# A change to a kernel

A Trainium2 kernel in Tile. Each change is traced through the code before it is run; then its result is given, and at the end why.

## The inputs

From the reference program:

~~~python
D_MODEL = 1024
BATCH = 1
SEQ = 512
DEPTH = 1
CHUNK = 64
ROPE_THETA = 10000.0
RMS_EPS = 1e-6
NEG_INF = -1e30
A_HEADS = 8
A_HEAD_DIM = 64
A_WIDTH = A_HEADS * A_HEAD_DIM
IDX_HEADS = 8
IDX_DIM = 64
IDX_ROPE_DIM = 32
TOPK_MAX = 256
SPARSE_Q_BLOCK = 32
B_HEADS = 8
B_NOPE_DIM = 64
B_ROPE_DIM = 32
B_QK_DIM = B_NOPE_DIM + B_ROPE_DIM
B_V_DIM = 64
B_WIDTH = B_HEADS * B_V_DIM
Q_LORA = 384
KV_LORA = 256
DENSE_Q_BLOCK = 128
D_MIX = A_WIDTH + B_WIDTH
IN_SPLITS = (A_WIDTH, A_WIDTH, A_WIDTH, A_WIDTH, IDX_HEADS * IDX_DIM, IDX_DIM, IDX_HEADS,
             Q_LORA, KV_LORA, B_ROPE_DIM, B_WIDTH)
D_IN = 4 * A_WIDTH + IDX_HEADS * IDX_DIM + IDX_DIM + IDX_HEADS + Q_LORA + KV_LORA + B_ROPE_DIM + B_WIDTH
kernel_name = "hybrid_dsa_mla_parallel_heads"
_drawn_inputs = setup_inputs
def setup_inputs(seed: int = 0) -> dict:
    key = jax.random.key(seed)
    ks = jax.random.split(key, 12)
    f32 = jnp.float32
    def gain(k, n):
        return 1.0 + 0.02 * jax.random.normal(k, (DEPTH, n), f32)
    x = jax.random.normal(ks[0], (BATCH, SEQ, D_MODEL), f32)
    norm_gain = gain(ks[1], D_MODEL)
    w_in = jax.random.normal(ks[2], (DEPTH, D_MODEL, D_IN), f32) * D_MODEL ** -0.5
    a_q_norm = gain(ks[3], A_HEAD_DIM)
    a_k_norm = gain(ks[4], A_HEAD_DIM)
    b_q_latent_norm = gain(ks[5], Q_LORA)
    b_kv_latent_norm = gain(ks[6], KV_LORA)
    w_uq = jax.random.normal(ks[7], (DEPTH, Q_LORA, B_HEADS * B_QK_DIM), f32) * Q_LORA ** -0.5
    w_ukv = jax.random.normal(ks[8], (DEPTH, KV_LORA, B_HEADS * (B_NOPE_DIM + B_V_DIM)), f32) * KV_LORA ** -0.5
    b_q_norm = gain(ks[9], B_QK_DIM)
    b_k_norm = gain(ks[10], B_QK_DIM)
    w_out = jax.random.normal(ks[11], (DEPTH, D_MIX, D_MODEL), f32) * D_MIX ** -0.5
    return {"x": x, "norm_gain": norm_gain, "w_in": w_in, "a_q_norm": a_q_norm,
            "a_k_norm": a_k_norm, "b_q_latent_norm": b_q_latent_norm,
            "b_kv_latent_norm": b_kv_latent_norm, "w_uq": w_uq, "w_ukv": w_ukv,
            "b_q_norm": b_q_norm, "b_k_norm": b_k_norm, "w_out": w_out}
def setup_inputs(seed=0):
    import zlib
    import numpy as np
    out = dict(_drawn_inputs(seed))
    spreads = {}
    factors = {'norm_gain': 6.317,
     'a_q_norm': 8.0,
     'a_k_norm': 8.0,
     'b_q_latent_norm': 8.0,
     'b_kv_latent_norm': 8.0,
     'b_q_norm': 8.0,
     'b_k_norm': 8.0}
    for name, (base, spread) in spreads.items():
        noise = np.random.default_rng([zlib.crc32(name.encode()), seed]).standard_normal(out[name].shape)
        drawn = base * np.exp(spread * noise) if base else spread * noise
        out[name] = __import__('jax').numpy.asarray(drawn.astype(out[name].dtype))
    for name, factor in factors.items():
        out[name] = (out[name] * factor).astype(out[name].dtype)
    return out
~~~

## The kernel

This version passes the check below.

~~~python
from contextlib import ExitStack
import numpy as np
import concourse.bass as bass
import concourse.tile as tile
from concourse import mybir
from concourse._compat import with_exitstack
F32 = mybir.dt.float32
F32R = mybir.dt.float32r
AF = mybir.ActivationFunctionType
OP = mybir.AluOpType
AX = mybir.AxisListType
S = 512
D = 1024
NT = S // 128
EPS = 1e-6
NEG = -1e30
TOPK = 128
COL = {"q_a": 0, "k_a": 512, "v_a": 1024, "g_a": 1536, "q_i": 2048, "k_i": 2560,
       "c_q": 2632, "c_kv": 3016, "k_rope": 3272, "g_b": 3304}
def constants():
    pos = np.arange(S, dtype=np.float32)
    def table(d):
        half = d // 2
        freqs = np.power(10000.0, -np.arange(half) * 2.0 / d).astype(np.float32)
        ang = (pos[:, None] * freqs[None, :]).astype(np.float64)
        c, s = np.cos(ang), np.sin(ang)
        t = np.stack([np.concatenate([c, c], 1), np.concatenate([-s, s], 1)], 1)
        return t.reshape(NT, 128, 2, d).transpose(1, 2, 0, 3).reshape(128, -1).astype(np.float32)
    q = np.arange(128)
    mask = np.where((q[None, :] // 64) <= (q[:, None] // 64), 0.0, NEG).astype(np.float32)
    wide = np.concatenate([np.zeros((128, 384), np.float32), mask], 1)
    freqs = np.power(10000.0, -np.arange(16) * 2.0 / 32).astype(np.float32)
    ang = (pos[None, :] * freqs[:, None]).astype(np.float64)
    c, s = np.cos(ang), np.sin(ang)
    head = np.stack([np.concatenate([c, c, np.ones((32, S))]), np.concatenate([-s, s, np.zeros((32, S))])], 1)
    feat = np.concatenate([head, head]).reshape(128, -1).astype(np.float32)
    return np.ascontiguousarray(
        np.concatenate([table(64), table(32), np.eye(128, dtype=np.float32), wide, feat], 1))
AHEAD = 8
BANKS = {"mm": 3, "tr": 2, "sc": 2, "pv": 1}
LAG_KI = 7500
LAG_SMALL = 2500
LAG_QI = 3000
LAG_SCALE = 4200
LAG_QA = 6800
LAG_KA = 10500
KEEP_SMALL = 1
KEEP_QI = 5
KEEP_GATE = 9
KEEP_QK = 9
KEEP_LATENT = 9
KEEP_EXP = 4
KEEP_UP = 4
WARM = 11
QI_SKEW = 1.99
QI_BANK = "mm", "mm", "tr", "sc"
QI_POOL = True
TK = (2, 5, 5, 13, 12, 6)
I0, I1, I2 = 9, 5, 20
B0, B1, B2, B3, B4 = 9, 84, 23, 11, 7
F0 = 6
A0, A1, OA = 2, 62, 18
W_A = (3, 2, 2)
STEPS_B = [("q", 0, 3), ("t", 1, 2), ("q", 0, 2), ("v", -2, 0), ("p", -1, 0), ("q", 0, 1), ("v", -2, 1),
           ("t", 1, 1), ("q", 0, 0), ("p", -1, 1), ("t", 1, 0), ("p", -1, 2)]
STEPS_A = [("q", 0, 3), ("q", 0, 2), ("v", -2, 0), ("v", -2, 1), ("q", 0, 1), ("p", -1, 1), ("p", -1, 0),
           ("q", 0, 0), ("p", -1, 2)]
DRAIN_B = [("p", 0, 2), ("v", -1, 0), ("p", 0, 0), ("v", -1, 1), ("p", 0, 1), ("v", 0, 0), ("v", 0, 1)]
DRAIN_A = [("v", -1, 0), ("p", 0, 0), ("v", -1, 1), ("p", 0, 1), ("v", 0, 0), ("p", 0, 2), ("v", 0, 1)]
TURN_BANK = ("pv", "tr", "tr")
PT_BANK_B = ("tr", "mm", "tr")
PT_BANK_A = ("mm", "tr", "tr")
Z_POOL_B, Z_POOL_A = (1, 3), (3, 0)
@with_exitstack
def layer(ctx: ExitStack, tc: tile.TileContext, x, norm_gain, w_in, a_q_norm, a_k_norm, b_q_latent,
          b_kv_latent, w_uq, w_ukv, b_q_norm, b_k_norm, w_out, cst, out):
    nc = tc.nc
    P = ctx.enter_context(tc.tile_pool(name="sb", bufs=1))
    PS = ctx.enter_context(tc.tile_pool(name="ps", bufs=1, space=bass.MemoryType.PSUM))
    ctx.enter_context(tc.manual_schedule(engines={mybir.EngineType.PE}))
    E = lambda e: nc.gpsimd if e == "P" else nc.vector
    BUFS = {"tmp": 5, "sml": 12, "b8": 4, "qk8": 4, "V": 2, "gm": 11, "bq": 2, "pt2": 4, "pt1": 4, "wst": 3, "wh": 9,
            "wl": 9, "z0": 2, "z1": 2, "z2": 2, "z3": 2, "m8": 4}
    def sb(tag, shape, dt=F32, name=None):
        return P.tile(list(shape), dt, name=name or tag, tag=tag, bufs=BUFS[tag])
    def tmp(shape=(128, 512)):
        return sb("tmp", shape)
    def small(n):
        return sb("sml", (128, n))
    def psum(tag):
        return PS.tile([128, 512], F32, name=tag, tag=tag, bufs=BANKS[tag])
    def f32(ap):
        return ap.bitcast(F32)
    def rows(ap, n):
        return bass.AP(tensor=ap.tensor, offset=ap.offset, ap=[[0, 128], [1, n]])
    def tok(t):
        return slice(t * 128, t * 128 + 128)
    clock = [0.0]
    waiting = []
    def matmul(o, l, r, start, stop):
        nc.tensor.matmul(o, l, r, start=start, stop=stop)
        clock[0] += max(r.shape[-1], 128) * 0.417
    def transpose(o, i, idn):
        nc.tensor.transpose(o, i, idn)
        clock[0] += 107.0
    def later(ns, fn, served=False):
        waiting.append((clock[0] + ns, len(waiting), fn, served))
    def serve(served=True):
        due = [w for w in waiting if w[0] <= clock[0] and w[3] == served]
        if due:
            w = min(due, key=lambda e: e[:2])
            waiting.remove(w)
            w[2]()
        return due
    def tick():
        while serve(False):
            pass
    def settle():
        while waiting:
            w = min(waiting, key=lambda e: e[:2])
            waiting.remove(w)
            w[2]()
    def run(g):
        for _ in g:
            tick()
    def take(g, n):
        for _ in range(n):
            if next(g, None) is None:
                return
            yield 1
    def weave(*streams):
        live = [[g, n, 0] for g, n in streams]
        while live:
            s = min(live, key=lambda e: e[2] / e[1])
            if next(s[0], None) is None:
                live.remove(s)
            s[2] += 1
            tick()
    def low(g, offset):
        while True:
            with tc.high_priority(offset=-offset):
                if next(g, None) is None:
                    return
            yield 1
    def mm3(o, lh, ll, rh, rl, first, last):
        matmul(o, lh, rh, first, False)
        matmul(o, lh, rl, False, False)
        matmul(o, ll, rh, False, last)
    def mm3w(o, lh, ll, rh, rl, first, last):
        matmul(o, lh, rh, first, False)
        matmul(o, ll, rh, False, False)
        matmul(o, lh, rl, False, last)
    def mm2(o, l, rh, rl, first, last):
        matmul(o, l, rh, first, False)
        matmul(o, l, rl, False, last)
    xv = x.rearrange("(t p) d -> p t d", p=128)
    xin = [sb("qk8", (128, 2, D), name=f"xin{i}") for i in range(2)]
    ident = P.tile([128, 128], F32, name="ident")
    grow = sb("z0", (128, 128), name="grow")
    wst = sb("qk8", (128, 8, 104), name="smw")
    wv = w_in.rearrange("(k p) c -> p k c", p=128)
    SWH, SWL = sb("V", (128, 8, 104), F32R, "swh"), sb("V", (128, 8, 104), F32R, "swl")
    for t in range(NT):
        nc.sync.dma_start(xin[t // 2][:, t % 2], xv[:, t])
    for a in range(0, 8, 4):
        ks = slice(a, a + 4)
        nc.sync.dma_start(wst[:, ks, 72:104], wv[:, ks, 3272:3304])
        nc.sync.dma_start(wst[:, ks, 0:72], wv[:, ks, 2560:2632])
    nc.gpsimd.memset(ident, 1.0)
    nc.gpsimd.affine_select(ident, ident, pattern=[[-1, 128]], compare_op=OP.is_equal, fill=0.0, base=0, channel_multiplier=1)
    nhalf = P.tile([128, 8], F32, name="nhalf")
    nc.gpsimd.memset(nhalf, -0.5)
    epsc = P.tile([128, 1], F32, name="epsc")
    nc.gpsimd.memset(epsc, EPS)
    def rsqrt(dst, src):
        return nc.gpsimd.tensor_tensor(dst, src, nhalf[:, :src.shape[-1]], op=OP.pow)
    copies, subs, dsubs, used = [], [], [], [0]
    def after(v, u):
        tc.add_manual_dep(v.ins, u.ins.name, mybir.DependencyInfo(
            mybir.DependencyClass.NoSync, mybir.DependencyReason.DATA), reason="order")
    def chain(*ins):
        for v, u in zip(ins[1:], ins):
            after(v, u)
    zero = sb("pt2", (128, 512), name="zero")
    nc.vector.memset(zero, 0.0)
    warm = psum("tr")
    for _ in range(WARM):
        matmul(warm, zero[:, 0:128].bitcast(F32R), zero.bitcast(F32R), True, True)
    turns = [sb("pt2", (128, S), name=f"turns{i}") for i in range(2)]
    reach = sb("z1", (128, 256), name="reach")
    nc.scalar.dma_start(reach[0:16, 0:16], x.rearrange("(p r) d -> p r d", r=16)[16:32, 0, 0:16])
    wake = P.tile([128, 1], F32, name="wake")
    wake_ = nc.scalar.activation(wake, epsc, AF.Square)
    for d in (nc.scalar.dma_start(grow[0:8], norm_gain.rearrange("(k p) -> k p", p=128)),
              nc.scalar.dma_start(grow[8:11], b_q_latent.rearrange("(k p) -> k p", p=128)),
              nc.scalar.dma_start(grow[11:13], b_kv_latent.rearrange("(k p) -> k p", p=128))):
        after(d, wake_)
    def first(ins, m):
        for c in copies[used[0] + 1 + m:]:
            after(c, ins)
    plan, where, done = [], {}, []
    IN = {"q_a": 0, "k_a": 512, "v_a": 1024, "g_a": 1536, "q_i": 2048, "g_b": 3304}
    def weight(name, eng="P", high="A"):
        part = None
        if "/" in name:
            name, part = name.split("/")
        if name in IN:
            w, k0, k1, c, n = w_in, 0, 8, IN[name], 512
        elif name == "c_q":
            w, k0, k1, c, n = w_in, 0, 8, 2632, 384
        elif name == "c_kv":
            w, k0, k1, c, n = w_in, 0, 8, 3016, 256
        elif name[:3] == "ukv":
            w, k0, k1, c, n = w_ukv, 0, 2, 512 * int(name[3]), 512
        elif name[:2] == "uq":
            w, k0, k1, c, n = w_uq, 0, 3, 384 * int(name[2]), 384
        else:
            k0, k1 = {"ob": (4, 8), "oa": (0, 3), "oz": (3, 4)}[name[:2]]
            w, c, n = w_out, 512 * int(name[2]), 512
        ks = list(range(k0, k1))
        if part:
            a, b = part.split(":")
            ks = ks[int(a):int(b)]
        for i, k in enumerate(ks):
            where[name, k - k0] = len(plan)
            plan.append((w, k, c, n, eng[i % len(eng)], high[i % len(high)]))
    def chunk(w, k, c, n, eng, he):
        st = sb("gm" if len(done) < 8 else "wst", (128, n), name="wst")
        nc.sync.dma_start(st, w[k * 128:(k + 1) * 128, c:c + n])
        h = sb("wh", (128, n), F32R)
        l = sb("wl", (128, n), F32R)
        if he == "A":
            copies.append(nc.scalar.copy(h, st))
        else:
            E(he).tensor_copy(h, st)
        i = E(eng).tensor_tensor(l, st, f32(h), op=OP.subtract)
        (subs if eng == "P" else dsubs).append(i)
        return h, l
    def wt(name, i):
        j = where[name, i]
        used[0] = max(used[0], j)
        while len(done) < min(len(plan), j + AHEAD):
            done.append(chunk(*plan[len(done)]))
        return done[j]
    weight("q_i", "PPPD")
    weight("c_kv", "P")
    weight("c_q", "PD")
    for n in ("g_b/0:2", "ukv0", "g_b/2:3", "uq0", "g_b/3:5", "ukv1", "g_b/5:6", "uq1", "g_b/6:8"):
        weight(n, "P")
    for n in ("g_a", "q_a", "k_a", "v_a", "ob0", "ob1", "oa0", "oa1", "oz0", "oz1"):
        weight(n, *{'oa1': ('PPPD', 'AD'), 'oz1': ('PPPD',)}.get(n, "P"))
    def tok_jobs(name, nk, lh, ll, n, tiles, use, c=0, mm3=mm3):
        def job(t):
            def step(a, k):
                h, l = wt(name, k)
                mm3(a[:, :n], lh(k)[:, tok(t)], ll(k)[:, tok(t)], h[:, c:c + n], l[:, c:c + n], k == 0, k == nk - 1)
            return nk, step, lambda a: use(t, a)
        return [job(t) for t in tiles]
    def feat_jobs(name, nk, rh, rl, tiles, use):
        def job(c, m):
            def step(a, k):
                h, l = name(k) if callable(name) else wt(name, k)
                mm3(a[:m], h[:, c:c + m], l[:, c:c + m], rh(k), rl(k), k == 0, k == nk - 1)
            return nk, step, lambda a: use((c, m), a)
        return [job(c, m) for c, m in tiles]
    def stream(jobs, group=2, banks=("mm",), skew=True):
        order, start = [], 0
        for i, (nk, _, _) in enumerate(jobs):
            s = start if skew else start - start % nk
            order += [(s + k, i, k) for k in range(nk)]
            start += nk / group if skew in (True, False) else skew
        acc = {}
        for _, i, k in sorted(order):
            nk, step, use = jobs[i]
            if k == 0:
                acc[i] = psum(banks[i % len(banks)])
            step(acc[i], k)
            if k == nk - 1:
                use(acc.pop(i))
            yield 1
    gains = P.tile([128, 13], F32, name="gains")
    XH = [sb("b8", (128, 4, S), F32R, f"xh{i}") for i in range(2)]
    XL = [sb("b8", (128, 4, S), F32R, f"xl{i}") for i in range(2)]
    def xh(k):
        return XH[k // 4][:, k % 4]
    def xl(k):
        return XL[k // 4][:, k % 4]
    SQ, TTR, POW, SCL = {}, {}, {}, {}
    for t in range(NT):
        xt = xin[t // 2][:, t % 2]
        r = small(4)
        sq = tmp(), tmp()
        SQ[t] = nc.scalar.activation(sq[0], xt[:, 0:512], AF.Square, scale=D ** -0.5, accum_out=r[:, 0:1])
        TTR[t] = nc.vector.tensor_tensor_reduce(sq[1], xt[:, 512:], xt[:, 512:], 1.0 / D, EPS, OP.mult, OP.add, r[:, 1:2])
        POW[t] = nc.gpsimd.tensor_tensor(r[:, 2:3], r[:, 0:1], r[:, 1:2], op=OP.add), rsqrt(r[:, 3:4], r[:, 2:3])
        SCL[t] = []
        for xs in (xt[:, 0:512], xt[:, 512:]) if t in (0, 3) else (xt,):
            e = nc.gpsimd if t == 3 else nc.vector
            if t == 3:
                SCL[t].append(e.tensor_scalar(xs, xs, r[:, 3:4], 0.0, op0=OP.mult, op1=OP.add))
            else:
                SCL[t].append(e.tensor_scalar(xs, xs, r[:, 3:4], None, op0=OP.mult))
    xb, XA, XD = {}, {}, {}
    def x_turn(t):
        hf = t // 2
        if t % 2 == 0:
            xb[hf] = [psum(b) for b in (("mm", "mm", "mm", "pv"), ("tr", "tr", "sc", "sc"))[hf]]
        for k in range(8):
            c = (k % 2) * 256 + (t % 2) * 128
            transpose(xb[hf][k // 2][:, c:c + 128], xin[hf][:, t % 2, k * 128:k * 128 + 128], ident)
        parts = lambda k: [xb[hf][k // 2][:, (k % 2) * 256:(k % 2) * 256 + 256]] + [
            f(k)[:, hf * 256:hf * 256 + 256] for f in (xh, xl)]
        for b in range(0, 8 if t % 2 else 0, 2):
            for k in (b, b + 1):
                p, h, l = parts(k)
                XA[hf, k] = nc.scalar.activation(h, p, AF.Copy, scale=gains[:, k:k + 1])
            for k in (b, b + 1):
                p, h, l = parts(k)
                XD[hf, k] = nc.vector.scalar_tensor_tensor(l, p, gains[:, k:k + 1], f32(h), op0=OP.mult, op1=OP.subtract)
    cs32 = P.tile([128, 2, NT, 32], F32, name="cs32")
    wide = P.tile([128, 512], F32, name="wide")
    gb = P.tile([128, 2, 96], F32, name="gb")
    ga = P.tile([128, 2, 64], F32, name="ga")
    def table(dst, raw, g, d):
        h = d // 2
        after(nc.gpsimd.tensor_tensor(dst[:, 0], raw[:, 0], g[:, None, :].to_broadcast([128, NT, d]), op=OP.mult), SINE[-1])
        for a, b in ((0, h), (h, 0)):
            after(nc.gpsimd.tensor_tensor(dst[:, 1, :, a:a + h], raw[:, 1, :, a:a + h],
                                          g[:, None, b:b + h].to_broadcast([128, NT, h]), op=OP.mult), SINE[-1])
    TB = [P.tile([128, 2, NT, 32], F32, name=f"tb{i}") for i in range(2)]
    TA = [P.tile([128, 2, NT, 64], F32, name=f"ta{i}") for i in range(2)]
    gcol = P.tile([128, 3], F32, name="gcol")
    def tables():
        raw = tmp((128, 2, NT, 64))
        nc.sync.dma_start(raw, cst[:, 0:512])
        for i in range(2):
            table(TB[i], cs32, gb[:, i, 64:96], 32)
        nc.gpsimd.memset(gcol[:, 0:1], 1.0)
        nc.gpsimd.tensor_tensor(gcol[0:64, 0:1], gcol[0:64, 1:2], gcol[0:64, 2:3], op=OP.mult)
        for i in range(2):
            table(TA[i], raw, ga[:, i], 64)
    def halves(ap):
        return ap.rearrange("p h (s d) -> p h s d", s=2)
    def rope_mul(m1, m2, src, tab, t, heads, d):
        h = d // 2
        nc.vector.tensor_tensor(
            halves(m2), halves(src)[:, :, ::-1, :],
            tab[:, 1, t].rearrange("p (s d) -> p s d", s=2)[:, None].to_broadcast([128, heads, 2, h]), op=OP.mult)
        nc.vector.tensor_tensor(m1, src, tab[:, 0, t][:, None, :].to_broadcast([128, heads, d]), op=OP.mult)
    def split(h, l, p):
        return nc.scalar.copy(h, p), nc.vector.tensor_tensor(l, p, f32(h), op=OP.subtract)
    sm = P.tile([128, NT, 40], F32, name="sm")
    HALF = slice(0, 64), slice(64, 128)
    KIH = sb("z3", (128, S), F32R, "kih")
    KIL = sb("z3", (128, S), F32R, "kil")
    QSUM, SINE = [], []
    def use_small(_, a):
        st, m = tmp(), tmp()
        first(nc.scalar.copy(st[64:104], a[64:104]), KEEP_SMALL)
        w = sb("bq", (64, S))
        nc.vector.stream_shuffle(w, a[0:64], [(i + 16) % 32 for i in range(32)])
        nc.vector.tensor_tensor(a[0:64], a[0:64], turns[0][0:64], op=OP.mult)
        nc.gpsimd.tensor_tensor(w, w, turns[1][0:64], op=OP.mult)
        nc.vector.tensor_tensor(a[0:64], a[0:64], w, op=OP.add)
        for u in range(2):
            nc.scalar.copy(KIH[HALF[u]], a[0:64])
        for u in range(2):
            kil = nc.vector.tensor_tensor(KIL[HALF[u]], a[0:64], f32(KIH[0:64]), op=OP.subtract)
        def turn():
            p = psum("tr")
            for t in range(NT):
                transpose(p[:, t * 40:t * 40 + 40], st[64:104, tok(t)], ident[64:104, 64:104])
            p3 = p[:, :160].rearrange("p (t c) -> p t c", t=NT)
            nc.scalar.copy(sm, p3)
            nc.scalar.activation(sm[:, :, 0:8], sm[:, :, 0:8], AF.Copy, scale=512 ** -0.5)
        later(LAG_SMALL, turn)
    dve = [None]
    cq, ckv, cqs, ckvs = [], [], [], []
    def latent(a, gcol, hl, sqs, tag):
        h = sb(tag, (128, S), F32R, "lath")
        l = sb(tag, (128, S), F32R, "latl")
        sq = tmp()
        g = gains[:, gcol + len(hl):gcol + len(hl) + 1]
        e = nc.scalar.activation(h, a, AF.Copy, scale=g)
        first(e, KEEP_LATENT)
        after(nc.scalar.activation(sq, a, AF.Square), e)
        dve[0] = nc.vector.scalar_tensor_tensor(l, a, g, f32(h), op0=OP.mult, op1=OP.subtract).ins
        if sqs:
            nc.gpsimd.tensor_tensor(sqs[0], sqs[0], sq, op=OP.add)
        else:
            sqs.append(sq)
        hl.append((h, l))
    def lat_q(_, a):
        latent(a, 8, cq, cqs, "gm")
    def lat_kv(_, a):
        latent(a, 11, ckv, ckvs, "pt2")
    def qi_jobs():
        def job(g):
            def step(a, k):
                h, l = wt("q_i", k)
                mm3(a[:, :384], h[:, tok(g)], l[:, tok(g)], xh(k)[:, 128:], xl(k)[:, 128:], k == 0, k == 7)
            return 8, step, lambda a: use_qi(g, a)
        return [job(g) for g in range(4)]
    x_turn(0)
    gp = psum("sc")
    transpose(gp[:, :13], grow[:13], ident[:13, :13])
    gains_ = nc.scalar.copy(gains, gp[:, :13])
    x_turn(1)
    x_turn(2)
    sm_acc = psum("mm")
    def small_step(hf, k):
        c = slice(hf * 256, hf * 256 + 256)
        matmul(sm_acc[:104, c], SWH[:, k], xh(k)[:, c], hf == 0 and k == 0, False)
        matmul(sm_acc[:104, c], SWH[:, k], xl(k)[:, c], False, False)
    SWA, SWD = [], []
    for a in range(0, 8, 4):
        ks = slice(a, a + 4)
        SWA.append((nc.gpsimd.tensor_copy if a else nc.scalar.copy)(SWH[:, ks], wst[:, ks]))
    for k in range(4):
        small_step(0, k)
    x_turn(3)
    for k in range(4, 8):
        small_step(0, k)
    for a in range(0, 8, 4):
        ks = slice(a, a + 4)
        SWD.append(nc.vector.tensor_tensor(SWL[:, ks], wst[:, ks], f32(SWH[:, ks]), op=OP.subtract))
    qi_ = stream(qi_jobs(), 4, QI_BANK, QI_SKEW)
    for i, ks in enumerate(((0,), (1,), (2, 3), (4, 5), (6, 7))):
        for k in ks:
            small_step(1, k)
        run(take(qi_, i // 2 + 1))
        if i == 0:
            xa, xd = [[f[hf, k] for hf in range(2) for k in range(8)] for f in (XA, XD)]
            chain(wake_, SQ[0], SQ[1], SQ[2], gains_, *xa[:2], SQ[3], SWA[0], *xa[2:8], copies[0],
                  *xa[8:10], copies[1], *xa[10:12], copies[2], *xa[12:], copies[3], copies[4])
            chain(TTR[0], TTR[1], *SCL[0], *SCL[1], TTR[2], TTR[3], xd[0], *SCL[2], *xd[1:], dsubs[0], *SWD)
            chain(*POW[0], *POW[1], *POW[2], *POW[3], *SCL[3], SWA[1], *subs[:3])
        if i == 2:
            nc.sync.dma_start(cs32, cst[:, 512:768])
            for i in range(2):
                nc.sync.dma_start(turns[i], cst[:, 1408 + i * S:1408 + i * S + S])
    for k in range(8):
        matmul(sm_acc[:104], SWL[:, k], xh(k), False, k == 7)
    nc.sync.dma_start(wide, cst[:, 896:1408])
    for i, (b, a) in enumerate(((b_q_norm, a_q_norm), (b_k_norm, a_k_norm))):
        nc.sync.dma_start(gcol[0:64, 1 + i:2 + i], b[0:64].rearrange("(p o) -> p o", o=1))
        nc.sync.dma_start(gb[:, i], rows(b, 96))
        nc.sync.dma_start(ga[:, i], rows(a, 64))
    use_small(None, sm_acc)
    HALF = slice(0, 64), slice(64, 128)
    QI = [sb("qk8", (128, 4, 384), F32R, f"qi{u}") for u in range(2)]
    def use_qi(g, a):
        w = sb("bq", (128, 384))
        p = a[:, :384]
        nc.vector.stream_shuffle(w, p, [(i + 16) % 32 for i in range(32)])
        nc.vector.tensor_tensor(p, p, turns[0][:, 128:], op=OP.mult)
        sine = (nc.gpsimd if QI_POOL else nc.vector).tensor_tensor(w, w, turns[1][:, 128:], op=OP.mult)
        SINE.append(sine)
        QSUM.append(nc.vector.tensor_tensor(p, p, w, op=OP.add))
        for u in range(2):
            nc.scalar.copy(QI[u][HALF[u], g], p[HALF[u]])
        for u in range(2):
            nc.vector.tensor_tensor(QI[u][HALF[1 - u], g], p[HALF[u]], f32(QI[u][HALF[u], g]), op=OP.subtract)
    run(qi_)
    with tc.issue_after(subs[-1].ins):
        tables()
    masks = {0: wide[:, 384:512]}
    ACC = {t: P.tile([128, (t + 1) * 128], F32, name=f"acc{t}") for t in (1, 2, 3)}
    def index():
        for t in (3, 2, 1):
            n = (t + 1) * 128
            acc = masks[t] = ACC[t]
            for h in range(8):
                u = h % 2
                p = psum(("sc", "tr")[h % 2])
                matmul(p[:, :n], QI[u][:, h // 2, tok(t - 1)], KIH[:, :n], True, False)
                matmul(p[:, :n], QI[u][:, h // 2, tok(t - 1)], KIL[:, :n], False, True)
                r = p
                nc.scalar.activation(r[:, :n], p[:, :n], AF.Relu)
                w = sm[:, t, h:h + 1]
                if h == 0:
                    nc.vector.scalar_tensor_tensor(acc, r[:, :n], w, wide[:, 512 - n:], op0=OP.mult, op1=OP.add)
                else:
                    dve[0] = nc.vector.scalar_tensor_tensor(acc, r[:, :n], w, acc, op0=OP.mult, op1=OP.add).ins
                yield 1
    MR, MR_KEY = [], 40
    def topk():
        for _ in range(TOPK // 8):
            for t in (3, 2, 1):
                with tc.issue_after(dve[0]):
                    m = sb("m8", (128, 8))
                    nc.vector.max(m, masks[t])
                    MR.append(nc.vector.match_replace(masks[t], m, masks[t], -3e38))
                    dve[0] = MR[-1].ins
                yield 1
        for t in (1, 2, 3):
            nc.vector.tensor_scalar(masks[t], masks[t], -2e38, NEG, op0=OP.is_gt, op1=OP.mult)
    ix = index()
    lkv = stream(feat_jobs("c_kv", 8, xh, xl, [(0, 128), (128, 128)], lat_kv), 2, ("mm", "pv"), 3)
    lq = stream(feat_jobs("c_q", 8, xh, xl, [(0, 128), (128, 128), (256, 128)], lat_q), 3, ("mm",), True)
    run(take(lkv, I0))
    weave((lkv, 16 - I0), (take(ix, I1), I1))
    weave((take(lq, I2), I2), (ix, 24 - I1))
    tk = topk()
    rl = P.tile([128, 8], F32, name="rl")
    rlx = P.tile([128, 16], F32, name="rlx")
    kr = P.tile([128, NT, 32], F32, name="kr")
    kb = P.tile([128, NT], F32, name="kb")
    t8 = P.tile([128, 16], F32, name="t8")
    def latent_scales():
        for i, (s, n) in ((1, (ckvs[0], 256)), (0, (cqs[0], 384))):
            p = psum("tr")
            for t in range(NT):
                transpose(p[:, tok(t)], s[:, tok(t)], ident)
            c = slice(8 + 4 * i, 12 + 4 * i)
            if i:
                nc.vector.tensor_reduce(t8[:, c], p.rearrange("p (t c) -> p t c", t=NT), axis=AX.X, op=OP.add)
            else:
                m = tmp()
                for t in range(NT):
                    nc.scalar.activation(m[:, tok(t)], p[:, tok(t)], AF.Copy, accum_out=t8[:, 8 + t:9 + t])
            nc.vector.tensor_scalar(t8[:, 4 * i:4 * i + 4], t8[:, c], 1.0 / n, EPS, op0=OP.mult, op1=OP.add)
        rsqrt(rl, t8[:, 0:8])
        nc.scalar.activation(rlx[:, 0:4], rl[:, 0:4], AF.Copy, scale=96 ** -0.5)
        nc.scalar.activation(rlx[:, 8:12], rl[:, 4:8], AF.Copy, scale=0.5)
        nc.scalar.activation(rlx[:, 12:16], rl[:, 0:4], AF.Copy, scale=-(96 ** -0.5))
    weave((lq, 24 - I2), (take(tk, TK[0]), TK[0]))
    gA, gB = [], []
    def gate_jobs(name, res):
        def use(_, a):
            g = sb("gm", (128, S), name="gate")
            first(nc.scalar.activation(g, a, AF.Tanh, scale=0.5), KEEP_GATE)
            dve[0] = nc.vector.scalar_tensor_tensor(g, g, 1.0, a, op0=OP.add, op1=OP.mult).ins
            res.append(g)
        return feat_jobs(name, 8, xh, xl, [(i * 128, 128) for i in range(4)], use)
    gb_ = stream(gate_jobs("g_b", gB), 4, ("pv", "mm", "mm", "mm"), 0.35)
    later(LAG_SCALE, latent_scales)
    weave((take(gb_, 8), 8), (take(tk, TK[1]), TK[1]))
    settle()
    sq = tmp((128, 2, NT, 32))
    ssr = small(4)
    src = sm[:, :, 8:40]
    nc.scalar.activation(sq[:, 0], src, AF.Square)
    nc.vector.tensor_reduce(ssr, sq[:, 0], axis=AX.X, op=OP.add)
    nc.vector.tensor_scalar(kb, ssr, 1.0 / 96, EPS, op0=OP.mult, op1=OP.add)
    nc.vector.tensor_tensor(kr, src, TB[1][:, 0], op=OP.mult)
    nc.vector.tensor_tensor(halves(sq[:, 1]), halves(src)[:, :, ::-1, :], halves(TB[1][:, 1]), op=OP.mult)
    nc.vector.tensor_tensor(kr, kr, sq[:, 1], op=OP.add)
    nc.gpsimd.tensor_tensor(rlx[:, 4:8], t8[:, 4:8], rl[:, 4:8], op=OP.mult)
    nc.gpsimd.tensor_tensor(kb, kb, t8[:, 4:8], op=OP.mult)
    nc.gpsimd.tensor_tensor(kr, kr, rlx[:, 4:8][:, :, None].to_broadcast([128, NT, 32]), op=OP.mult)
    KST, VB, QST = {}, {}, {}
    nqb = P.tile([128, NT, 8], F32, name="nqb")
    def up_kv(hf):
        K = KST[hf] = sb("qk8", (128, NT, 4, 96), name="kst")
        V = VB[hf] = sb("V", (128, NT, 4, 128), F32R, "vb")
        def use(t, a):
            a3 = a.rearrange("p (h d) -> p h d", h=4)
            sq = tmp((128, 4, 64))
            r = small(8)
            first(nc.scalar.activation(sq, a3[:, :, 0:64], AF.Square, scale=96 ** -0.5), KEEP_UP)
            first(nc.scalar.activation(V[:, t, :, 0:64], a3[:, :, 64:128], AF.Copy, scale=rlx[:, 8 + t:9 + t]), KEEP_UP)
            nc.vector.tensor_reduce(r[:, 0:4], sq, axis=AX.X, op=OP.add)
            nc.scalar.activation(r[:, 0:4], r[:, 0:4], AF.Identity, bias=kb[:, t:t + 1])
            nc.vector.scalar_tensor_tensor(V[:, t, :, 64:128], a3[:, :, 64:128], rlx[:, 8 + t:9 + t],
                                           f32(V[:, t, :, 0:64]), op0=OP.mult, op1=OP.subtract)
            rsqrt(r[:, 4:8], r[:, 0:4])
            nc.gpsimd.tensor_tensor(K[:, t, :, 64:96], kr[:, t][:, None, :].to_broadcast([128, 4, 32]),
                                    r[:, 4:8][:, :, None].to_broadcast([128, 4, 32]), op=OP.mult)
            nc.vector.tensor_tensor(K[:, t, :, 0:64], a3[:, :, 0:64],
                                    r[:, 4:8][:, :, None].to_broadcast([128, 4, 64]), op=OP.mult)
        yield from stream(tok_jobs(f"ukv{hf}", 2, lambda k: ckv[k][0], lambda k: ckv[k][1], 512, range(NT), use), 1, ("sc", "tr"))
    def up_q(hf):
        Q = QST[hf] = sb("qk8", (128, NT, 4, 96), name="qst")
        def use(t, a):
            a3 = a[:, :384].rearrange("p (h d) -> p h d", h=4)
            sq = tmp((128, 4, 96))
            r = small(8)
            m = tmp((128, 4, 32))
            first(nc.scalar.activation(sq, a3, AF.Square, scale=rlx[:, t:t + 1]), KEEP_UP)
            first(nc.scalar.copy(Q[:, t, :, 0:64], a3[:, :, 0:64]), KEEP_UP)
            rope_mul(Q[:, t, :, 64:96], m, a3[:, :, 64:96], TB[0], t, 4, 32)
            nc.vector.tensor_reduce(r[:, 0:4], sq, axis=AX.X, op=OP.add)
            nc.scalar.activation(r[:, 0:4], r[:, 0:4], AF.Identity, bias=epsc)
            rsqrt(r[:, 4:8], r[:, 0:4])
            nc.scalar.activation(nqb[:, t, hf * 4:hf * 4 + 4], r[:, 4:8], AF.Copy, scale=rlx[:, 12 + t:13 + t])
            nc.gpsimd.tensor_tensor(Q[:, t, :, 64:96], Q[:, t, :, 64:96], m, op=OP.add)
        yield from stream(tok_jobs(f"uq{hf}", 3, lambda k: cq[k][0], lambda k: cq[k][1], 384, range(NT), use), 1, ("sc", "tr"))
    def up(hf):
        yield from up_kv(hf)
        yield from up_q(hf)
    weave((up(0), 20), (take(gb_, 12), 12), (take(tk, TK[2]), TK[2]))
    weave((up(1), 20), (gb_, 12), (take(tk, TK[3]), TK[3]))
    PTB = [[(0, 0), (0, 1), (0, 2), (0, 3)], [(1, 1), (1, 2), (1, 3), (3, 3)], [(2, 2), (2, 3)]]
    def attention(heads, turn, score, mask, nq, V, gate, finish):
        Z, PT, OV, R = {}, {}, {}, {}
        SP, END, ZM = {}, {}, {}
        def qk(h, t):
            n = (t + 1) * 128
            sc = psum("sc")
            score(h, t, sc[:, :n], n)
            z = Z[h, t] = sb(f"z{t}", (128, n))
            if t % 2:
                R[h] = small(6)
            r, i = R[h], t % 2
            m = nc.vector.tensor_tensor_reduce(z, sc[:, :n], mask(t), nq(h, t), 3e38, OP.add, OP.min, r[:, i:i + 1])
            dve[0], ZM[h, t] = m.ins, m
            e = nc.scalar.activation(z, z, AF.Exp, bias=r[:, i:i + 1], scale=-1.0, accum_out=r[:, 2 + i:3 + i])
            if not turn:
                first(e, KEEP_EXP)
            if not turn and h == 1 and t >= 2:
                after(e, END[0][1])
                if t == 2:
                    after(m, END[0][0])
                    after(ZM[h, 3], m)
            elif not turn and h > 1 and t == 3:
                after(m, SP[h - 2, 0][1])
                if h == 7:
                    for v, u in zip((m, e), END[6]):
                        after(v, u)
            elif not turn and h == 6 and t in (1, 2):
                after(m, SP[h - 2, 2][1] if t == 2 else OV[h - 2, 1])
            if not turn and h and t == 0:
                after(e, SP[h - 1, 0][0])
            if turn and (h, t) == (0, 2):
                after(KSP[1], m)
            if not turn and (h, t) == (0, 0):
                after(VLOW[-1], m)
            if not turn and t == 1:
                after(END[h][0], m)
            if i:
                return
            END[h] = [nc.vector.reciprocal(r[:, 4:6], r[:, 2:4])]
            for u in (t + 1, t):
                z, w = Z[h, u], r[:, 4 + u % 2:5 + u % 2]
                if u in (Z_POOL_B if turn else Z_POOL_A):
                    nc.gpsimd.tensor_scalar(z, z, w, 0.0, op0=OP.mult, op1=OP.add)
                else:
                    END[h].append(nc.scalar.activation(z, z, AF.Copy, scale=w))
        def pt(h, b):
            p = psum((PT_BANK_B if turn else PT_BANK_A)[b])
            n = len(PTB[b]) * 128
            for i, (j, t) in enumerate(PTB[b]):
                transpose(p[:, tok(i)], Z[h, t][:, tok(j)], ident)
            tag = "pt2" if n == 512 else "pt1"
            ph, pl = sb(tag, (128, n), F32R, "ph"), sb(tag, (128, n), F32R, "pl")
            SP[h, b] = split(ph, pl, p[:, :n])
            if not turn:
                first(SP[h, b][0], KEEP_EXP)
            if not turn and b == 2:
                for v, u in zip(SP[h, 2], SP[h, 0]):
                    after(v, u)
                if h == 6:
                    ADD["pl"] = SP[h, 2][1]
                    if ("oa", 0, 0) in ADD:
                        after(ADD["oa", 0, 0], ADD["pl"])
            PT[h, b] = ph, pl
            if turn and b == 1 and h > 1:
                serve()
        def pv(h, part):
            v = [V(h, j) for j in range(NT)]
            if part == 0:
                OV[h] = psum("pv")
                mm2(OV[h], v[0], *PT[h, 0], True, False)
                return
            o = OV[h]
            h1, l1 = PT[h, 1]
            mm2(o[:, 128:], v[1], h1[:, :384], l1[:, :384], False, False)
            mm2(o[:, 256:], v[2], *PT[h, 2], False, False)
            mm2(o[:, 384:], v[3], h1[:, 384:], l1[:, 384:], False, True)
            if h % 2 == 0:
                OV["ov"] = tmp()
            ov = OV["ov"]
            d, s = (slice(0, 64), slice(64, 128)) if h % 2 == 0 else (slice(64, 128), slice(0, 64))
            nc.scalar.copy(ov[d], o[s])
            OV[h, 1] = nc.vector.tensor_tensor(ov[d], o[d], ov[d], op=OP.add)
            if h % 2:
                eng = nc.vector if not turn and h == n - 1 else (nc.vector if turn else nc.gpsimd)
                eng.tensor_tensor(ov, ov, gate(h // 2), op=OP.mult)
                mh, ml = finish(h // 2)
                nc.scalar.copy(mh, ov)
                (nc.vector if h == 5 else eng).tensor_tensor(ml, ov, f32(mh), op=OP.subtract)
        a, n = heads[0], heads[-1] + 1
        fns = dict(q=qk, t=turn, v=pv, p=pt)
        def ops(i):
            for f, d, x in STEPS_B if turn else STEPS_A:
                yield fns[f], i + d, x
        def drain():
            h = n - 1
            for f, d, x in DRAIN_B if turn else DRAIN_A:
                yield fns[f], h + d, x
        for i in range(a, n + 1):
            for f, h, x in ops(i) if i < n else drain():
                if a <= h < n:
                    f(h, x)
                    yield 1
    BT, A, KSP = {}, {}, {}
    KL = P.tile([128, 4, S], F32R, name="kl")
    def turn_b(h, w):
        src, ts = (KST, range(NT)) if w == 2 else (QST, (2 * w, 2 * w + 1))
        n = len(ts) * 128
        p = psum(TURN_BANK[w])
        for i, t in enumerate(ts):
            transpose(p[:96, tok(i)], src[h // 4][:, t, h % 4], ident)
        if w == 2:
            assert not A.get("k_a")
            hl = KL.rearrange("p g c -> p (g c)")[:96, h % 2 * 1024:h % 2 * 1024 + 1024].rearrange("p (u c) -> p u c", u=2)
        else:
            hl = sb("bq", (96, 2, n), F32R, "bhl")
        if w == 2:
            KSP[h] = split(hl[:, 0], hl[:, 1], p[:96, :n])[1]
        else:
            nc.scalar.activation(hl[:, 0], p[:96, :n], AF.Copy, scale=gcol[:96, 0:1])
            nc.vector.scalar_tensor_tensor(hl[:, 1], p[:96, :n], gcol[:96, 0:1], f32(hl[:, 0]), op0=OP.mult, op1=OP.subtract)
        BT[h, w] = hl[:, 0], hl[:, 1]
    def score_b(h, t, o, n):
        (qh, ql), (kh, kl) = BT[h, t // 2], BT[h, 2]
        mm3(o, qh[:, tok(t % 2)], ql[:, tok(t % 2)], kh[:, :n], kl[:, :n], True, True)
    MB, ADD = {}, {}
    def finish_b(p):
        if p == 3:
            MB[p] = [sb("bq", (128, S), F32R, x) for x in ("mbh", "mbl")]
        else:
            MB[p] = [sb("gm", (128, S), F32R, x) for x in ("mbh", "mbl")]
        return MB[p]
    att_b = attention(range(8), turn_b, score_b, lambda t: wide[:, 512 - (t + 1) * 128:], lambda h, t: nqb[:, t, h:h + 1],
                      lambda h, j: VB[h // 4][:, j, h % 4], lambda p: gB[p], finish_b)
    DUP = lambda b, a, e=nc.sync: e.dma_start(f32(b), f32(a))
    nqa = P.tile([128, NT, 8], F32, name="nqa")
    def proj(name, tab):
        def use(t, a):
            q, m = tmp((128, 8, 64)), tmp((128, 8, 64))
            r = small(16)
            a3 = a.rearrange("p (h d) -> p h d", h=8)
            first(nc.scalar.activation(m, a3, AF.Square, scale=0.125), KEEP_QK)
            nc.vector.tensor_reduce(r[:, 0:8], m, axis=AX.X, op=OP.add)
            c = q if name == "q_a" else a3
            rope_mul(c, m, a3, tab, t, 8, 64)
            nc.scalar.activation(r[:, 0:8], r[:, 0:8], AF.Identity, bias=epsc)
            rsqrt(r[:, 8:16], r[:, 0:8])
            sum_ = (nc.gpsimd if name == "q_a" else nc.vector).tensor_tensor(q, c, m, op=OP.add)
            if name == "k_a" and t == NT - 1:
                after(MR[MR_KEY], sum_)
            if name == "q_a":
                nc.scalar.activation(nqa[:, t], r[:, 8:16], AF.Copy, scale=-0.125)
            else:
                dve[0] = nc.vector.tensor_tensor(q, q, r[:, 8:16][:, :, None].to_broadcast([128, 8, 64]), op=OP.mult).ins
            def turn():
                p = psum("sc" if name == "q_a" else "tr")
                q2 = q.rearrange("p h d -> p (h d)")
                for i in range(4):
                    transpose(p[:, tok(i)], q2[:, tok(i)], ident)
                if name not in A:
                    A[name] = [sb("qk8", (128, 4, S), F32R, f"{name}{u}") for u in range(2)]
                hi = q2.bitcast(F32R)
                lo = sb("tmp", (128, 512), F32R, "qlo") if name == "q_a" else None
                nc.scalar.copy(hi, p)
                l3 = lo.rearrange("p (h c) -> p h c", h=4) if lo is not None else KL[:, :, tok(t)]
                h3 = hi.rearrange("p (h c) -> p h c", h=4)
                nc.vector.tensor_tensor(l3, p.rearrange("p (h c) -> p h c", h=4), f32(h3), op=OP.subtract)
                for u in range(2):
                    a, b = [A[name][u][HALF[v], :, tok(t)] for v in (u, 1 - u)]
                    if name == "q_a":
                        DUP(a, h3[HALF[u]])
                        DUP(b, l3[HALF[u]])
                    else:
                        DUP(a, h3[HALF[u]], nc.scalar if u else nc.sync)
                        DUP(b, h3[HALF[u]], nc.scalar if u else nc.sync)
            later(LAG_QA if name == 'q_a' else LAG_KA, turn, name == "q_a")
        return tok_jobs(name, 8, xh, xl, 512, range(NT), use)
    VA, VLOW = {}, []
    def proj_v():
        def use(t, a):
            a3 = a.rearrange("p (h d) -> p h d", h=8)
            if t % 2 == 0:
                VA[t // 2] = sb("V", (128, 2, 8, 128), F32R, "va")
            v = VA[t // 2][:, t % 2]
            nc.scalar.activation(v[:, :, 0:64], a3, AF.Copy, scale=0.5)
            VLOW.append(nc.vector.scalar_tensor_tensor(v[:, :, 64:128], a3, 0.5, f32(v[:, :, 0:64]),
                                                       op0=OP.mult, op1=OP.subtract))
            dve[0] = VLOW[-1].ins
        return tok_jobs("v_a", 8, xh, xl, 512, range(NT), use)
    fb = stream(gate_jobs("g_a", gA) + proj("q_a", TA[0]) + proj("k_a", TA[1]) + proj_v(), skew=True)
    for i, w in enumerate((2, 1, 0)):
        run(take(fb, W_A[i]))
        turn_b(0, w)
    run(take(fb, 8 - sum(W_A)))
    weave((take(att_b, B0), B0), (take(fb, F0), F0))
    weave((take(att_b, B1 - B0), B1 - B0), (take(fb, 56 - F0), 56 - F0), (take(tk, TK[4]), TK[4]))
    weave((att_b, 100 - B1), (take(fb, B2), B2))
    waiting[:] = [w[:3] + (False,) for w in waiting]
    weave((take(fb, 40 - B2 - 8 + B3), 32 - B2 + B3), (take(tk, TK[5]), TK[5]))
    weave((take(fb, 32 - B3 - B4), 32 - B3 - B4), (tk, 48 - sum(TK)))
    MAH = sb("b8", (128, 4, S), F32R, "mah")
    MAL = sb("b8", (128, 4, S), F32R, "mal")
    QZ = [sb("tmp", (128, S), F32R, "qz") for _ in range(2)]
    def fill_qz(h):
        g, u = h // 2, h % 2
        DUP(QZ[u][HALF[u]], A["q_a"][u][HALF[u], g])
    for u in range(2):
        nc.gpsimd.memset(f32(QZ[u][HALF[1 - u]]), 0.0)
        fill_qz(u)
    def score_a(h, t, o, n):
        g, u = h // 2, h % 2
        matmul(o, A["q_a"][u][:, g, tok(t)], A["k_a"][u][:, g, :n], True, False)
        matmul(o, QZ[u][:, tok(t)], KL[:, g, :n], False, True)
        if t == 2 and 0 < h < 7:
            fill_qz(h + 1)
    att_a = attention(range(8), None, score_a, lambda t: masks[t], lambda h, t: nqa[:, t, h:h + 1],
                      lambda h, j: VA[j // 2][:, j % 2, h], lambda p: gA[p], lambda p: (MAH[:, p], MAL[:, p]))
    OB = [sb("b8", (128, NT, 512), name="ob") for _ in range(2)]
    ov_ = out.rearrange("(t p) d -> p t d", p=128)
    loads = [(c, t) for c in range(2) for t in range(NT)]
    def load():
        for c, t in loads[:1]:
            nc.sync.dma_start(OB[c][:, t], xv[:, t, c * 512:c * 512 + 512])
            del loads[0]
    load()
    load()
    def out_part(name, nk, mh, ml, last=False):
        jobs = []
        def job(c, t, a, n):
            def use(t, p):
                o = OB[c][:, t, a:a + n]
                ADD[name, c, t] = nc.vector.tensor_tensor(o, p[:, :n], o, op=OP.add)
                if (name, c, t) == ("oa", 0, 0) and "pl" in ADD:
                    after(ADD[name, c, t], ADD["pl"])
                load()
                if last:
                    (nc.scalar if (t + a // 256) % 2 else nc.sync).dma_start(ov_[:, t, c * 512 + a:c * 512 + a + n], o)
            return tok_jobs(f"{name}{c}", nk, mh, ml, n, [t], use, a)
        for c in range(2):
            for t in range(NT):
                if last and c == 1 and t == NT - 1:
                    jobs += job(c, t, 0, 256) + job(c, t, 256, 256)
                else:
                    jobs += job(c, t, 0, 512)
        yield from stream(jobs, skew=False)
    weave((fb, B4), (take(att_a, A0), A0))
    weave((take(att_a, A1 - A0), A1 - A0), (out_part("ob", 4, lambda k: MB[k][0], lambda k: MB[k][1]), 32))
    weave((att_a, 72 - A1), (out_part("oa", 3, lambda k: MAH[:, k], lambda k: MAL[:, k]), OA))
    run(out_part("oz", 1, lambda k: MAH[:, 3], lambda k: MAL[:, 3], True))
_INS = ["x", "norm_gain", "w_in", "a_q_norm", "a_k_norm", "b_q_latent_norm", "b_kv_latent_norm", "w_uq", "w_ukv",
        "b_q_norm", "b_k_norm", "w_out"]
def kernel(**inputs):
    import concourse.bacc as _bacc
    from concourse.bass_utils import run_bass_kernel_spmd as _run
    nc = _bacc.Bacc("TRN2", target_bir_lowering=False, num_devices=1)
    arrays, args = {}, []
    for name in _INS:
        a = np.ascontiguousarray(inputs[name])[0]
        arrays[f"in_{name}"] = a
        args.append(nc.dram_tensor(f"in_{name}", a.shape, mybir.dt.from_np(a.dtype), kind="ExternalInput").ap())
    c = constants()
    arrays["cst"] = c
    args.append(nc.dram_tensor("cst", c.shape, mybir.dt.from_np(c.dtype), kind="ExternalInput").ap())
    args.append(nc.dram_tensor("out", (S, D), F32, kind="ExternalOutput").ap())
    with tile.TileContext(nc, schedule_with_timeline_sim=True) as tc:
        layer(tc, *args)
    r = _run(nc, [arrays], core_ids=[0])
    return r.results[0]["out"].reshape(1, S, D)
~~~

## The check

Each version is built for the chip and then run in the instruction-level simulator with its race detector on. The run must end, and the outputs must be finite and agree with the reference within bounds. A version can fail by a data race, a semaphore race, a deadlock, NaN or inf, wrong values, a read of memory that it has not written, or a refusal by the build. The simulator fills memory that was never written with NaN and refuses most reads of bytes that still belong to an earlier tile. Tile gives a tile its slot at its first write; tiles of one tag take their slots in the order in which the code first writes them, while other ready work may be reordered; a deadlock over slots is found when the kernel is built.

## Change 1, to the kernel above

~~~diff
--- before.py
+++ after.py
@@ -53,10 +53,10 @@
 KEEP_UP = 4
 WARM = 11
 QI_SKEW = 1.99
-QI_BANK = "mm", "mm", "tr", "sc"
+QI_BANK = "tr", "sc", "pv", "mm"
 QI_POOL = True
 TK = (2, 5, 5, 13, 12, 6)
-I0, I1, I2 = 9, 5, 20
+I0, I2 = 4, 18
 B0, B1, B2, B3, B4 = 9, 84, 23, 11, 7
 F0 = 6
 A0, A1, OA = 2, 62, 18
@@ -186,7 +186,6 @@
     warm = psum("tr")
     for _ in range(WARM):
         matmul(warm, zero[:, 0:128].bitcast(F32R), zero.bitcast(F32R), True, True)
-    turns = [sb("pt2", (128, S), name=f"turns{i}") for i in range(2)]
     reach = sb("z1", (128, 256), name="reach")
     nc.scalar.dma_start(reach[0:16, 0:16], x.rearrange("(p r) d -> p r d", r=16)[16:32, 0, 0:16])
     wake = P.tile([128, 1], F32, name="wake")
@@ -242,8 +241,8 @@
         while len(done) < min(len(plan), j + AHEAD):
             done.append(chunk(*plan[len(done)]))
         return done[j]
+    weight("c_kv", "P")
     weight("q_i", "PPPD")
-    weight("c_kv", "P")
     weight("c_q", "PD")
     for n in ("g_b/0:2", "ukv0", "g_b/2:3", "uq0", "g_b/3:5", "ukv1", "g_b/5:6", "uq1", "g_b/6:8"):
         weight(n, "P")
@@ -294,9 +293,9 @@
         TTR[t] = nc.vector.tensor_tensor_reduce(sq[1], xt[:, 512:], xt[:, 512:], 1.0 / D, EPS, OP.mult, OP.add, r[:, 1:2])
         POW[t] = nc.gpsimd.tensor_tensor(r[:, 2:3], r[:, 0:1], r[:, 1:2], op=OP.add), rsqrt(r[:, 3:4], r[:, 2:3])
         SCL[t] = []
-        for xs in (xt[:, 0:512], xt[:, 512:]) if t in (0, 3) else (xt,):
-            e = nc.gpsimd if t == 3 else nc.vector
-            if t == 3:
+        for xs in (xt[:, 0:512], xt[:, 512:]) if t in (0, 2) else (xt,):
+            e = nc.gpsimd if t == 2 else nc.vector
+            if t == 2:
                 SCL[t].append(e.tensor_scalar(xs, xs, r[:, 3:4], 0.0, op0=OP.mult, op1=OP.add))
             else:
                 SCL[t].append(e.tensor_scalar(xs, xs, r[:, 3:4], None, op0=OP.mult))
@@ -408,39 +407,52 @@
     x_turn(1)
     x_turn(2)
     sm_acc = psum("mm")
+    kv_acc = [psum("mm") for _ in range(2)]
     def small_step(hf, k):
         c = slice(hf * 256, hf * 256 + 256)
         matmul(sm_acc[:104, c], SWH[:, k], xh(k)[:, c], hf == 0 and k == 0, False)
         matmul(sm_acc[:104, c], SWH[:, k], xl(k)[:, c], False, False)
+    def kv_step(hf, j, k):
+        c, m = slice(hf * 256, hf * 256 + 256), slice(j * 128, j * 128 + 128)
+        h, l = wt("c_kv", k)
+        mm3(kv_acc[j][:, c], h[:, m], l[:, m], xh(k)[:, c], xl(k)[:, c], hf == 0 and k == 0, hf == 1 and k == 7)
     SWA, SWD = [], []
     for a in range(0, 8, 4):
         ks = slice(a, a + 4)
-        SWA.append((nc.gpsimd.tensor_copy if a else nc.scalar.copy)(SWH[:, ks], wst[:, ks]))
-    for k in range(4):
-        small_step(0, k)
-    x_turn(3)
-    for k in range(4, 8):
-        small_step(0, k)
+        SWA.append(nc.gpsimd.tensor_copy(SWH[:, ks], wst[:, ks]))
+    def hf0(seq):
+        for e in seq.split():
+            if e[0] == "s":
+                small_step(0, int(e[1]))
+            elif e[0] == "k":
+                kv_step(0, int(e[1]), int(e[2]))
+            else:
+                x_turn(3)
+    hf0("s0 s1 s2 s3 k00 k01 k02 k10 s4 k11 k03 s5 k12 k04 k13 s6 k14 s7 k05 T k15 k06 k07 k16 k17")
+    xa, xd = [[f[hf, k] for hf in range(2) for k in range(8)] for f in (XA, XD)]
+    chain(wake_, SQ[0], SQ[1], SQ[2], gains_, SQ[3], xa[0], xa[1], xa[2], copies[0], xa[3], xa[4], copies[1], xa[5], copies[2], xa[6], copies[3], xa[7], copies[4], copies[5], xa[8], xa[9], copies[6], xa[10], xa[11], copies[7], xa[12], xa[13], xa[14], xa[15])
+    chain(TTR[0], TTR[1], *SCL[0], TTR[2], *SCL[1], TTR[3], xd[0], xd[1], xd[2], xd[3], xd[4], xd[5], xd[6], xd[7], *SCL[3], xd[8], xd[9], xd[10], xd[11], xd[12], xd[13], xd[14], xd[15])
+    chain(*POW[0], *POW[1], *POW[2], *SCL[2], SWA[0], *POW[3], subs[0], subs[1], SWA[1], subs[2], subs[3], subs[4], subs[5], subs[6], subs[7])
     for a in range(0, 8, 4):
         ks = slice(a, a + 4)
         SWD.append(nc.vector.tensor_tensor(SWL[:, ks], wst[:, ks], f32(SWH[:, ks]), op=OP.subtract))
+    after(SWD[0], xd[15])
+    turns = [sb("gm", (128, S), name=f"turns{i}") for i in range(2)]
+    nc.sync.dma_start(cs32, cst[:, 512:768])
+    for i in range(2):
+        nc.sync.dma_start(turns[i], cst[:, 1408 + i * S:1408 + i * S + S])
+    for k in range(8):
+        small_step(1, k)
+        for j in range(2):
+            kv_step(1, j, k)
+        if k == 5:
+            for k_ in range(0, 4):
+                matmul(sm_acc[:104], SWL[:, k_], xh(k_), False, False)
+    for k in range(4, 8):
+        matmul(sm_acc[:104], SWL[:, k], xh(k), False, k == 7)
+    for j in range(2):
+        lat_kv(None, kv_acc[j])
     qi_ = stream(qi_jobs(), 4, QI_BANK, QI_SKEW)
-    for i, ks in enumerate(((0,), (1,), (2, 3), (4, 5), (6, 7))):
-        for k in ks:
-            small_step(1, k)
-        run(take(qi_, i // 2 + 1))
-        if i == 0:
-            xa, xd = [[f[hf, k] for hf in range(2) for k in range(8)] for f in (XA, XD)]
-            chain(wake_, SQ[0], SQ[1], SQ[2], gains_, *xa[:2], SQ[3], SWA[0], *xa[2:8], copies[0],
-                  *xa[8:10], copies[1], *xa[10:12], copies[2], *xa[12:], copies[3], copies[4])
-            chain(TTR[0], TTR[1], *SCL[0], *SCL[1], TTR[2], TTR[3], xd[0], *SCL[2], *xd[1:], dsubs[0], *SWD)
-            chain(*POW[0], *POW[1], *POW[2], *POW[3], *SCL[3], SWA[1], *subs[:3])
-        if i == 2:
-            nc.sync.dma_start(cs32, cst[:, 512:768])
-            for i in range(2):
-                nc.sync.dma_start(turns[i], cst[:, 1408 + i * S:1408 + i * S + S])
-    for k in range(8):
-        matmul(sm_acc[:104], SWL[:, k], xh(k), False, k == 7)
     nc.sync.dma_start(wide, cst[:, 896:1408])
     for i, (b, a) in enumerate(((b_q_norm, a_q_norm), (b_k_norm, a_k_norm))):
         nc.sync.dma_start(gcol[0:64, 1 + i:2 + i], b[0:64].rearrange("(p o) -> p o", o=1))
@@ -496,11 +508,9 @@
         for t in (1, 2, 3):
             nc.vector.tensor_scalar(masks[t], masks[t], -2e38, NEG, op0=OP.is_gt, op1=OP.mult)
     ix = index()
-    lkv = stream(feat_jobs("c_kv", 8, xh, xl, [(0, 128), (128, 128)], lat_kv), 2, ("mm", "pv"), 3)
     lq = stream(feat_jobs("c_q", 8, xh, xl, [(0, 128), (128, 128), (256, 128)], lat_q), 3, ("mm",), True)
-    run(take(lkv, I0))
-    weave((lkv, 16 - I0), (take(ix, I1), I1))
-    weave((take(lq, I2), I2), (ix, 24 - I1))
+    run(take(lq, I0))
+    weave((take(lq, I2), I2), (ix, 24))
     tk = topk()
     rl = P.tile([128, 8], F32, name="rl")
     rlx = P.tile([128, 16], F32, name="rlx")
@@ -524,7 +534,7 @@
         nc.scalar.activation(rlx[:, 0:4], rl[:, 0:4], AF.Copy, scale=96 ** -0.5)
         nc.scalar.activation(rlx[:, 8:12], rl[:, 4:8], AF.Copy, scale=0.5)
         nc.scalar.activation(rlx[:, 12:16], rl[:, 0:4], AF.Copy, scale=-(96 ** -0.5))
-    weave((lq, 24 - I2), (take(tk, TK[0]), TK[0]))
+    weave((lq, 24 - I0 - I2), (take(tk, TK[0]), TK[0]))
     gA, gB = [], []
     def gate_jobs(name, res):
         def use(_, a):
~~~

### Trace

1. The hunks in diff order.
 - Constants: `QI_BANK` becomes tr, sc, pv, mm. `I1` goes. `I0, I2 = 4, 18`.
 - `turns` leaves tag pt2 and is made later from tag gm.
 - `weight("c_kv", "P")` moves ahead of q_i, so c_kv holds chunks 0-7 and q_i 8-15.
 - Scaling: tile t=2 goes to Pool in halves, t=3 to DVE whole.
 - Front end: two `kv_acc` banks of mm, `kv_step`, an `hf0` sequence, both SWA copies on Pool, new chains, the cs32/turns loads moved, the SWL matmuls partly moved, `lat_kv` called directly, `qi_` started afterwards.
 - `lkv` is removed and the lq/ix weaves get new counts.

2. Names. Is `I1` still read? Its only uses were the two weaves, both replaced. `use_small` and `use_qi` read `turns` when called, after `turns = [sb("gm", ...)]`. `dsubs[0]` is no longer read. lq yields 3·8 = 24 steps: 4 + 18 + (24 - 4 - 18) = 24. ix yields 24 and is taken whole. The names and counts agree.

3. Coverage of `hf0`. The s entries are 0-7. k0 has 0,1,2,3,4,5,6,7 and k1 has 0,1,2,3,4,5,6,7, each once. `T` falls to the else arm and runs `x_turn(3)`. For hf=1 the loop runs k=0..7 for both j. SWL: 0-3 at k==5, 4-7 afterwards. Every product is present once.

4. Accumulation bits. `kv_step(0,j,0)` starts with first=True, and the Trainium skill states that this clears the bits of the whole 2 KiB bank on the written quadrants. Columns 256:512 are then clear, so `kv_step(1,j,0)` overwrites and later ones add. Each j has its own bank, so neither clears the other. In `sm_acc`, the SWL matmuls at k==5 span all 512 columns, and both halves already have their bits set by `small_step(0,*)` and `small_step(1,0)`, so they add. The missing stop on columns 0:256 of `kv_acc` is harmless on the chip: the skill says the last flag behaves as no flag.

5. Do the mm banks suffice? There are 3 slots: `xb[0]` holds three mm and one pv. `sm_acc` needs the bank of k=0,1 back (xa0, xa1, xd0, xd1), `kv_acc[0]` that of k=2,3, `kv_acc[1]` that of k=4,5. On PE, s0 comes first, k00 after s3, k10 after k02. k02 needs copies[2], which follows xa[5] on ACT; xd[5] follows on DVE. None of those wait on PE work after `x_turn(1)`, so the banks come free.

6. Can the three chains and PE order form a cycle? `gains_` needs the gp transpose, after `x_turn(0)`, after SCL[0], after POW[0]: SQ[0] and TTR[0], and by the chains also SQ[1], SQ[2] and TTR[1]. SQ[3] follows `gains_`; POW[3] follows SQ[3], TTR[3], SWA[0]. SCL[2] follows POW[2], which needs SQ[2] and TTR[2]; TTR[2] follows SCL[0]. `x_turn(2)` needs SCL[2] and an sc slot that gp returns through `gains_`. All precede s0.
 The tight point is T. Before it PE runs up to k05 and k14, needing copies[0..5], subs[0..5], SWA[1]. ACT places copies[5] before xa[8], and Pool places SWA[1] after subs[1]. `x_turn(3)` needs SCL[3], after xd[7], needing xa[7], before copies[4]. xa[8] then needs T. copies[6] and copies[7] come behind xa[9] and xa[11], and are used by k06, k07 after T. No edge points backward.
 Same-bank reads run xa[k], xa[k+1], xd[k], xd[k+1] in the code; the chains keep that order.

7. Weight slots. wh and wl have 9. During `hf0`, `wt("c_kv", 7)` makes chunks up to 14. Chunk 9 needs chunk 0's slot, still read by `kv_step(1,1,0)`. Does anything before that read need chunk 9? The kv and small steps use chunks 0-7 only, and the ACT chain stops at copies[7]. Chunk 8 takes the ninth slot. So chunks 9-14 merely wait.
 `first(..., KEEP_SMALL)` with used = 7 puts copies[9:] behind the st copy; that copy needs `sm_acc`, hence chunks 0-7 and SWL at most. `lat_kv` asks copies[17:], which is empty as 15 exist. No cycle here.

8. The wst staging has 3 slots. Chunks 8, 9, 10 load, chunk 11 follows sub 8, and 12 waits on chunk 9, hence on the st copy. The turns loads are written after chunk 14's load on the same queue. If they stay behind it, would st need turns? `nc.scalar.copy(st[64:104], a[64:104])` reads only `sm_acc`, and subs 8-11 need no turns. So even that order runs through.

9. Tags with a changed sequence.
 - gm, 11 slots: 8 stagings, 2 turns, then 6 latent tiles, which take the last slot and those of released stagings; turns are free after the last `use_qi`, before gates fill up.
 - pt2, 4 slots: zero and four kv latents; zero is released after the warm-up matmuls.
 - tmp, 5 slots: ckvs[0] is now held from earlier until `latent_scales`. Beside it live at most st, raw, cqs[0] and one passing square, five in all, and st goes when its turn runs. The `m` of `use_small` is never written, so takes no slot.

10. The st turn: lag 2500 after `use_small`, and each qi step adds 3·384·0.417 = 480, so it runs about step 6 of 32, before `index` reads `sm`. Its bank is tr; qi job 0 holds the other tr slot. Job 1 takes sc, job 2 pv (freed by `xb[0]`), job 3 mm. They all free themselves through `use_qi`.

11. `tc.issue_after(subs[-1].ins)`: after `run(qi_)` done reaches 23, and the last Pool sub is chunk 22 (c_q, even index). It needs chunk 13's slot, q_i 5, whose readers are in qi. qi needs no tables. The tables still come before `kr` and `kb`, so the wait is only longer.

12. Operands. Pool scales xin in SBUF and copies SWH from SBUF to F32R; `SWA[1]` had that form. No Pool operand is in PSUM: the new `lat_kv` reads PSUM on ACT and DVE, and Pool adds only tmp squares. `lat_kv` fills ckv in order j=0,1, with gains columns 11 and 12, as `ukv` reads them.

13. Weighing. No fault was found. The riskiest new access is the reading of c_kv chunks 0-7 a second time in the hf=1 loop while chunks 9-14 queue for their slots; `copies[used[0] + 1 + m:]` and the chain ending in copies[7] keep those later copies off its path. Remaining doubt is a slot order seen only by the builder. The forecast is a pass.

Verdict before the run: it passes the check (chance of passing: 84 in 100).

### Result

The version passed the check.

## Why change 1 passed

A near version deadlocked:

~~~text
DeadlockException: Deadlock detected!
Tile wst_311 (needed by I-312, InstDMACopy from kernel.py::228) is waiting for a slot of tag 'wst' (without tag= or offset=, a tile's tag is its name) of pool 'sb' (bufs=3); all of that tag's slots are held by wst_271, wst_280, wst_297.
Tile ob_3234 (needed by I-3236, InstDMACopy from kernel.py::826) is waiting for a slot of tag 'b8' of pool 'sb' (bufs=4); all of that tag's slots are held by xh0_106, xh1_107, xl0_108, xl1_109.
If the tiles on a line above must be live at the same time, raise bufs= for their tag or give some of them another tag.
  line 868, in kernel: with tile.TileContext(nc, schedule_with_timeline_sim=True) as tc:
~~~

From that version to this one:

~~~diff
--- before.py
+++ after.py
@@ -429,5 +429,5 @@
             else:
                 x_turn(3)
-    hf0("s0 s1 s2 s3 k00 k01 k02 k10 s4 k11 k03 s5 k12 k04 k13 s6 k05 k14 s7 k06 k15 T k07 k16 k17")
+    hf0("s0 s1 s2 s3 k00 k01 k02 k10 s4 k11 k03 s5 k12 k04 k13 s6 k14 s7 k05 T k15 k06 k07 k16 k17")
     xa, xd = [[f[hf, k] for hf in range(2) for k in range(8)] for f in (XA, XD)]
     chain(wake_, SQ[0], SQ[1], SQ[2], gains_, SQ[3], xa[0], xa[1], xa[2], copies[0], xa[3], xa[4], copies[1], xa[5], copies[2], xa[6], copies[3], xa[7], copies[4], copies[5], xa[8], xa[9], copies[6], xa[10], xa[11], copies[7], xa[12], xa[13], xa[14], xa[15])
~~~

The fragile place is where `x_turn(3)` sits in the `hf0` string. The rule comes from the code: `manual_schedule(engines={mybir.EngineType.PE})` keeps PE in written order, and the ACT `chain` puts `copies[6]` behind `xa[8], xa[9]`. With `weight("c_kv", "P")` first, `copies[6]` makes the high part that `k06` multiplies.

`xa[8]` and `xa[9]` belong to hf=1. They read `xb[1]`, complete only once `x_turn(3)` has transposed its tile. So T must precede k06, k07, k16 and k17 on PE. The passing string reads `k05 T k15 k06 k07 k16 k17`. Everything in front of T needs only chunks 0-5, and `copies[5]` stands before `xa[8]`. `SCL[3]`, which T needs, hangs on `xd[7]` and earlier work only.

The near string has `k06` before `T`: k06 waits for `copies[6]`, that for `xa[9]`, that for T, and T for k06. The message does not name this cycle. It shows the blocked tails: the likely reading is that `wst_271`, `wst_280` and `wst_297` are chunks 8, 9, 10, whose copies stand behind the stuck front end, and `wst_311` is chunk 11. The b8 tiles `xh0_106` to `xl1_109` cannot be released either. Moving k06 behind T, with k05 and k15 also shifted, is the only difference between the versions.

On a chip. No chip run of this version is shown, and a pass in the simulator leaves that open.

The trace in hindsight. The forecast was right. Step 6 decided it: it found T the tight point, counted `copies[0..5]` before it, and set `copies[6]` and `copies[7]` behind `xa[9]` and `xa[11]`, used after T. That is exactly the edge the near version reverses. One false statement there: "All precede s0". `POW[3]` follows `SWA[0]` on Pool, and nothing orders it before s0; the conclusion survives, since what `POW[3]` waits for (`SQ[3]`, `TTR[3]`, `SWA[0]`) needs neither s0 nor later PE work. Step 13 ranked the second reading of c_kv chunks as riskiest; the near run shows T against k06 is at least as sharp. The pass settles the slot-order doubts of steps 7 to 9 for this build.

To carry over. When matmuls are interleaved with transposes on a fixed-order PE queue and another engine's copies are chained, check that each weight copy a matmul needs does not stand behind a read of a transpose issued later on PE.
